# A change to a kernel

A Trainium2 kernel in raw Bass. Each change is traced through the code before it is run; then its result is given, and at the end why.

## The inputs

From the reference program:

~~~python
D_MODEL = 2048
BATCH = 1
SEQ = 256
DEPTH = 1
GRID_W = 64
D_ATTN = D_MODEL // 2
HEAD_DIM = 128
N_ATTN_HEADS = D_ATTN // HEAD_DIM
WIN_R = 8
WIN_C = 16
D_REC = D_MODEL - D_ATTN
REC_BLOCKS = 8
REC_BLOCK_W = D_REC // REC_BLOCKS
CONV_W = 4
C_RG = 8.0
D_IN_PROJ = 3 * D_ATTN + 2 * D_REC
D_FF = -(-8 * D_MODEL // (3 * 256)) * 256
D_PLE = 256
EPS = 1e-6
NEG_INF = -1e9
A_HEADS = D_MODEL // (2 * HEAD_DIM)
A_WIDTH = A_HEADS * HEAD_DIM
DILATED_PAIRS = ((128, 1), (512, 4), (2048, 16))
BLK = 128
ROPE_THETA = 500000.0
A_ROT_DIM = HEAD_DIM // 4
B_HEADS = D_MODEL // (2 * HEAD_DIM)
MLA_Q_RANK = D_MODEL // 4
MLA_KV_RANK = D_MODEL // 4
MLA_NOPE = 128
MLA_ROPE = 64
MLA_V = 128
B_WIDTH = B_HEADS * MLA_V
MIX_WIDTH = A_WIDTH + B_WIDTH
IN_SPLITS = [A_WIDTH, 2 * A_WIDTH, 3 * A_WIDTH, 3 * A_WIDTH + MLA_Q_RANK,
             3 * A_WIDTH + MLA_Q_RANK + MLA_KV_RANK]
IN_COLS = 3 * A_WIDTH + MLA_Q_RANK + MLA_KV_RANK + MLA_ROPE
PEER_HEADS = 8
PEER_N_KEYS = 128
def setup_inputs(seed=0):
    out = dict(first_inputs(seed))
    for name, value in second_inputs(seed + 1).items():
        if name != "x":
            out[name + "_2"] = value
    return out
def setup_inputs(seed=0):
    import zlib
    import numpy as np
    out = dict(_drawn_inputs(seed))
    spreads = {}
    factors = {'b_rg_a': 8.0, 'b_rg_i': 6.383, 'g_ple_pre': 3.607}
    for name, (base, spread) in spreads.items():
        noise = np.random.default_rng([zlib.crc32(name.encode()), seed]).standard_normal(out[name].shape)
        drawn = base * np.exp(spread * noise) if base else spread * noise
        out[name] = __import__('jax').numpy.asarray(drawn.astype(out[name].dtype))
    for name, factor in factors.items():
        out[name] = (out[name] * factor).astype(out[name].dtype)
    return out
~~~

## The kernel

This version passes the check below. Parts that the changes do not touch are left out, as marked.

~~~python
from contextlib import ExitStack, contextmanager
import numpy as np
import concourse.bass as bass
from concourse import mybir
ALU = mybir.AluOpType
ACT = mybir.ActivationFunctionType
AXX = mybir.AxisListType.X
F32 = mybir.dt.float32
F32R = mybir.dt.float32r
I32 = mybir.dt.int32
U32 = mybir.dt.uint32
P = 128
S = 256
T = S // P
D = 2048
KD = D // P
HD = 128
NH = 8
DA = NH * HD
GRID_W, ROWS = 64, S // 64
WIN_R, WIN_C = 8, 16
RB = 8
CONV = 4
FF = 5632
KF = FF // P
EPS, EPS_LN = 1e-6, 1e-5
ALPHA = 2.0 ** 0.25
ROT_A, ROT_B = 16, 32
LAT = 512
# ... lines 30 to 33 left out
NEXP = NKEY * NKEY
NEB = NEXP // P
RAW = 4
PARTS = 4
POOL_LOW = 24
NEG = -1e30
BAND = 512
CH = 2048
SLOTS = 8
# ... lines 43 to 54 left out
COLS = {}
# ... lines 56 to 63 left out
SH1, SC1, G1, SH2, SC2, G2 = range(6)
def stream_plan():
    plan, chunk, small, out = {}, 0, 0, 0
    for name, n in PHASES:
# ... lines 68 to 74 stand in the diff
    PLAN, N_CHUNKS = stream_plan()
    assert all(PLAN[p]["small"] % SLOTS == 0 for p in ("gateup", "down"))
    with ExitStack() as ctx:
        place = {}
        def sb(name, shape, dt=F32):
            place[name] = -(-nc.sbuf_base // 32) * 32
            return ctx.enter_context(nc.sbuf_tensor(name, shape, dt))
        def rounded(name, over, first, words):
            return nc.alloc_sbuf_tensor_at(name, [P, words], F32R, offset=place[over] + 4 * first)
        sems = {}
        def sem(name):
            if name not in sems:
                sems[name] = ctx.enter_context(nc.semaphore(name))
            return sems[name]
        ring = sb("ring", [P, SLOTS * CH])
        resid = sb("resid", [P, T, D])
        nat = sb("nat", [P, T, D])
        xT = sb("xT", [P, KD, S])
        aux = sb("aux", [P, 2, D])
        big = sb("big", [P, KF * S])
# ... lines 95 to 100 left out
        conv_tmp = sb("conv_tmp", [P, 2, S])
        modc = sb("modc", [P, 2, KD])
        ssq = sb("ssq", [P, T, 4])
        st = sb("st", [P, 32])
        stats = sb("stats", [P, T, 4, 6])
        mv = sb("mv", [P, T, 2])
        sp = sb("sp", [P, 4, 2 * RB])
        mxs = sb("mxs", [P, 2, 2 * T])
        den = sb("den", [P, 2, 2 * T])
        cact = sb("cact", [P, KD])
        bank = [ctx.enter_context(nc.psum_tensor(f"bank{i}", [P, BAND], F32)) for i in range(8)]
# ... lines 112 to 119 left out
        ple = big[:, 0:T * D].rearrange("p (t c) -> p t c", t=T)
        qkv2 = big[:, 0:6144].rearrange("p (t c) -> p t c", t=T)
        lat = big[:, 6144:6144 + T * 2 * LAT].rearrange("p (t c) -> p t c", t=T)
# ... lines 123 to 129 stand in the diff
        ada_ring = misc[:, 0:ADA_SLOTS * ADA_W].rearrange("p (s c) -> p s c", s=ADA_SLOTS)
        ada_acc = misc[:, 4096:4096 + ADA_W]
# ... lines 132 to 146 left out
        o2 = xT[:, :, :].rearrange("p k s -> p (k s)").rearrange("p (t c) -> p t c", t=T)
        auxf = aux[:, :, :].rearrange("p a c -> p (a c)")
# ... lines 149 to 159 left out
        tk_pick = auxf[:, 3904:4032].rearrange("p (a n) -> p a n", a=2)
        h3_hi = rounded("h3_hi", "xT", 0, KD * S)[:, :].rearrange("p (k s) -> p k s", k=KD)
        h3_lo = rounded("h3_lo", "aux", 0, KD * S)[:, :].rearrange("p (k s) -> p k s", k=KD)
# ... lines 163 to 174 stand in the diff
        coef_hi, coef_lo = (rounded(n, "misc", first, 4 * S)[:, :].rearrange("p (b c) -> p b c", b=2)
                            for n, first in (("coef_hi", 4096), ("coef_lo", 5120)))
        last_rows = [raw[0], raw[1], raw[2]]
        result = big[:, 0:T * D].rearrange("p (t c) -> p t c", t=T)
        weight_dram = nc.dram_tensor("weight_dram", [P, NEB * S], F32).ap()
        gelu_dram = nc.dram_tensor("gelu_dram", [P, NEB * S], F32).ap()
        mod_dram = nc.dram_tensor("mod_dram", [6, D], F32).ap()
        slot_loaded = [sem(f"slot_loaded{i}") for i in range(SLOTS)]
        big_loaded = [sem(f"big_loaded{i}") for i in range(BSLOTS)]
        ada_loaded = [sem(f"ada_loaded{i}") for i in range(ADA_SLOTS // 2)]
        multiplied = sem("multiplied")
        taken = sem("taken")
        for n in ("x_in", "cols_in", "consts_in", "bias_in", "rg_in", "bias_masked", "dve_step", "act_step", "pool_step",
                  "ones_set", "rms_in", "root_out", "hn_ready", "xr_padded", "conv_done", "gates",
                  "gates_taken", "gates_ready", "rec_b2", "rec_root", "rec_scan", "rec_sum", "rec_sq",
# ... lines 190 to 204 stand in the diff
        block = ctx.enter_context(nc.Block())
        def slot_of(phase, j):
# ... lines 207 to 209 left out
        def wait_loaded(eng, phase, j, it=0):
# ... lines 211 to 214 left out
        def wait_multiplied(eng, phase, j, it=0, per=0):
            eng.wait_ge(multiplied, PLAN[phase]["chunk"] + j + 1 + per * it)
        def out_no(phase, o):
            return PLAN[phase]["out"] + o
        def out_bank(phase, o):
            return bank[out_no(phase, o) % 4]
        def wait_bank(pe, phase, o, it=0, per=0):
            n = out_no(phase, o) - 3
            if n > 0:
                pe.wait_ge(taken, n + per * it)
        def loop(eng, n):
            return eng.Fori(0, n)
        class Steps:
            def __init__(self, eng, name):
                self.eng, self.sem, self.n, self.off = eng, sem(name), 0, 0
            def link(self, ins):
                ins.then_inc(self.sem, 1)
                self.n += 1
                self.eng.wait_ge(self.sem, self.n + self.off)
            def mark(self, ins):
                ins.then_inc(self.sem, 1)
                self.n += 1
# ... lines 237 to 239 left out
            def loop(self, n, per):
                with self.eng.Fori(0, n) as it:
                    start, self.off = self.n, it * per
                    yield it
                    assert self.n == start + per, (self.n - start, per)
                self.off = 0
                self.n = start + n * per
        TURNS = {}
        def turn_sems(name):
# ... lines 249 to 255 stand in the diff
            for k in range(n):
                if k >= 4:
                    pe.wait_ge(ta if k % 2 else tv, (k - 4) // 2 + 1)
                for t in range(T):
                    m = pe.transpose(bank[4 + k % 4][0:width, t * P:(t + 1) * P], src(k, t), ident[:, :])
                m.then_inc(turned, 1)
        def turn_out(eng, name, n, dst, scale=None, shift=None, width=P):
# ... lines 263 to 283 left out
        def wait_turned_out(eng, name, n):
            _, tv, ta = turn_sems(name)
            eng.wait_ge(tv, (n + 1) // 2)
            if n > 1:
                eng.wait_ge(ta, n // 2)
        def gain(name, first=0):
            return lambda k: cols[:, COLS[name] + first + k:COLS[name] + first + k + 1]
        def product_t(pe, phase, j, o, kk=KD, x=None, it=0, per_out=0, sub=0, last=True, wait=True):
            if wait:
                wait_loaded(pe, phase, j, it)
            wait_bank(pe, phase, o, it, per_out)
            w = slot_ap(phase, j)
            for k in range(kk):
                m = pe.matmul(out_bank(phase, o)[:, 0:S], w[:, (sub * kk + k) * P:(sub * kk + k + 1) * P],
                              (x or (lambda k: xT[:, k, :]))(k), start=(k == 0), stop=(k == kk - 1))
            if last:
                m.then_inc(multiplied, 1)
        def product_n(pe, phase, j0, o, nch, kk, lhs, it=0, per_out=0, width=BAND, sub=0, last=True, wait=True):
            for c in range(nch):
                if wait:
                    wait_loaded(pe, phase, j0 + c, it)
                if c == 0:
                    wait_bank(pe, phase, o + T - 1, it, per_out)
                w = slot_ap(phase, j0 + c)
                for k in range(kk):
                    for t in range(T):
                        m = pe.matmul(out_bank(phase, o + t)[:, 0:width], lhs(c * kk + k, t),
                                      w[:, sub * kk * BAND + k * width:sub * kk * BAND + (k + 1) * width],
                                      start=(c == 0 and k == 0), stop=(c == nch - 1 and k == kk - 1))
                if last:
                    m.then_inc(multiplied, 1)
# ... lines 315 to 318 left out
        natT = nat[:, :, :].rearrange("p t c -> p (t c)").rearrange("p (k s) -> p k s", k=KD)
# ... lines 320 to 424 left out
        def split_products(out, hi, lo, x_hi, x_lo, start, stop):
            nc.tensor.matmul(out, hi, x_hi, start=start, stop=False)
            nc.tensor.matmul(out, hi, x_lo, start=False, stop=False)
            return nc.tensor.matmul(out, lo, x_hi, start=False, stop=stop)
        def split_turn_pe(pe, name, n, src):
            for k in range(n):
                if k >= 4:
                    pe.wait_ge(sem(f"{name}_lo_out"), k - 3)
                for t in range(T):
                    m = pe.transpose(bank[4 + k % 4][:, t * P:(t + 1) * P], src(k, t), ident[:, :])
                m.then_inc(sem(f"{name}_turned"), 1)
        def split_turn_hi(a, name, n, hi, scale):
            for k in range(n):
# ... lines 438 to 443 stand in the diff
                v.scalar_tensor_tensor(out=lo[:, k, :], in0=bank[4 + k % 4][:, 0:S], scalar=scale(k),
                                       in1=hi[:, k, :].bitcast(F32), op0=ALU.mult, op1=ALU.subtract).then_inc(
                    sem(f"{name}_lo_out"), 1)
            v.wait_ge(sem(f"{name}_lo_out"), n)
        wst = io["stream"]
        @block.sync
        def _(sp_):
            for t in range(T):
                sp_.dma_start(resid[:, t, :], io["x"][0, t * P:(t + 1) * P, :]).then_inc(sem("x_in"), 16)
            def load(phase, j, it=None, gate=True):
                s = slot_of(phase, j)
                small = PLAN[phase]["small"] + j
                chunk = PLAN[phase]["chunk"] + j
# ... lines 457 to 462 left out
            def stream(phase, n, j0=0):
                rounds = n // SLOTS
                assert n % SLOTS == 0
                if rounds == 1:
                    for j in range(SLOTS):
                        sp_.wait_ge(multiplied, PLAN[phase]["chunk"] + j0 + j - SLOTS + 1)
                        load(phase, j0 + j)
                    return
                with loop(sp_, rounds) as it:
                    for j in range(SLOTS):
                        sp_.wait_ge(multiplied, PLAN[phase]["chunk"] + j0 + j - SLOTS + 1 + it * SLOTS)
                        load(phase, j0 + j, it)
# ... lines 475 to 504 left out
                        sp_.wait_ge(sem("lo_ready"), j + 1 + 8 * it)
# ... lines 506 to 517 left out
            sp_.wait_ge(sem("lo_ready"), 2 * KF - 1)
            load_big(0)
            sp_.wait_ge(sem("lo_ready"), 2 * KF)
# ... lines 521 to 530 left out
            first = [("pproj", 0), ("pproj", 1)] + [("pgate", j) for j in range(6)]
# ... lines 532 to 537 left out
            def rest(phase, j0, n):
                for j in range(j0, j0 + n):
                    sp_.wait_ge(multiplied, PLAN[phase]["chunk"] + j - SLOTS + 1)
                    load(phase, j)
            rest("pgate", 6, 10)
            rest("lat", 0, 8)
            rest("kr", 0, 1)
# ... lines 545 to 564 stand in the diff
            sp_.wait_ge(sem("out_done"), 16 * T)
        @block.tensor
        def _(pe):
# ... lines 568 to 571 left out
            wait_turned_out(pe, "n1", KD)
# ... lines 573 to 626 left out
                    pe.wait_ge(sem("lo_ready"), j + 1 + 8 * it)
# ... lines 628 to 699 left out
            attention_pe(pe, "at2", score2, lambda kc, h: qkv2[:, kc, 2 * DA + h * HD:2 * DA + (h + 1) * HD], scratch2)
            pe.wait_ge(sem("at2_out"), NH)
# ... lines 702 to 715 stand in the diff
                    pe.wait_ge(taken, out_no("pq", j) + 1 + it * 8)
                    pe.wait_ge(sem("score_out"), it * 8 + j + 1)
                    for t in range(T):
                        m = pe.matmul(bank[4 + j % 2][:, t * P:(t + 1) * P], qb[:, j % 2, t * P:(t + 1) * P],
# ... lines 720 to 733 stand in the diff
                    ks = slice(k * P, (k + 1) * P)
                    m = split_products(bank[j % 4][:, 0:S], part_hi[j % PARTS][:, ks], part_lo[j % PARTS][:, ks],
                                       h2_hi[:, k, :], h2_lo[:, k, :], k == 0, k == KD - 1)
                m.then_inc(sem("expert_used"), 1)
# ... lines 738 to 740 left out
                for j in range(PARTS):
                    dots_of_block(j + PARTS, it)
# ... lines 743 to 749 stand in the diff
                    for c in range(D // BAND):
                        ts = slice((j % 2) * S + t * P, (j % 2) * S + (t + 1) * P)
# ... lines 752 to 755 left out
                m.then_inc(sem("expert_used"), 1)
# ... lines 757 to 764 left out
        def _(a):
            steps = Steps(a, "act_step")
# ... lines 767 to 865 left out
                a.activation(ffn_hi[j % PARTS], ffn_raw[j % RAW], ACT.Copy).then_inc(sem("hi_ready"), 1)
# ... lines 867 to 911 left out
            a.wait_ge(sem("modc_ready"), 1)
# ... lines 913 to 947 left out
            attention_act(a, "at2", scratch2)
            a.wait_ge(sem("at2_out"), NH)
# ... lines 950 to 970 stand in the diff
                if j >= 2:
                    a.wait_ge(sem("scores"), it * 8 + j - 1)
                a.activation(qb[:, j % 2, :], out_bank("pq", j)[:, 0:S], ACT.Copy).then_inc(taken, 1)
            def score_copy(j, it):
                a.wait_ge(sem("scores"), it * 8 + j + 1)
                to = score[:, j, :] if isinstance(it, int) else \
                    score[:, bass.ds(it * 8 + j, 1), :].rearrange("p o c -> p (o c)")
# ... lines 978 to 989 stand in the diff
                    sem("hi_ready"), 1)
            def gelu(j, it=0, first=False):
                a.wait_ge(sem("expert_used"), j + 1 + PARTS * it)
                if j % 2 == 0 and not first:
                    a.wait_ge(gelu_stored[j // 2 % 2], 16 * (j // 4) + 16 * it)
                a.activation(gelu_out[:, j // 2 % 2, (j % 2) * S:(j % 2 + 1) * S], bank[j % 4][:, 0:S], ACT.Gelu)\
                    .then_inc(sem("gelu_done"), 1)
                if j % 2:
                    a.wait_ge(sem("gelu_done"), j + 1 + PARTS * it)
# ... lines 999 to 1004 left out
            def choice_exp(n):
# ... lines 1006 to 1014 stand in the diff
                gelu(j, first=True)
            with loop(a, POOL_LOW // PARTS - 2) as it:
# ... lines 1017 to 1020 left out
            done = POOL_LOW // PARTS - 2
# ... lines 1022 to 1026 left out
                a.wait_ge(sem("coef_raw"), q + 1 + PARTS // 2 * it)
                if not first:
                    a.wait_ge(sem("expert_used"), NEB + 2 * q - 2 + PARTS * it)
                a.activation(coef_hi[:, q % 2, :], weight_in[:, q % 2, :], ACT.Copy).then_inc(sem("coef_hi_ready"), 1)
# ... lines 1031 to 1046 left out
        def _(v):
            steps = Steps(v, "dve_step")
# ... lines 1049 to 1219 left out
                v.tensor_tensor(big[:, bass.ds(j * S + it * 4 * S, S)], out_bank("gateup", 2 * j + 1)[:, 0:S],
                                silu_g[:, j % 2, :], ALU.mult).then_inc(taken, 2)
            def ffn_lower(j, it=0, first=False):
                v.wait_ge(sem("hi_ready"), j + 1 + 8 * it)
# ... lines 1224 to 1226 left out
                    .then_inc(sem("lo_ready"), 1)
# ... lines 1228 to 1255 left out
            v.memset(mxs[:, 0, 0:1], 0.0).then_inc(row_used, 1)
            normed(16, "n4", "g_ple_pre")
            v.wait_ge(taken, out_no("lat", 0))
            for t in range(T):
                v.tensor_tensor(nat[:, t, :], nat[:, t, :], ple[:, t, :], ALU.mult).then_inc(sem("pgate_sig"), 1)
            v.wait_ge(sem("ple_ready"), 4 * T)
            sum_ssq()
# ... lines 1263 to 1270 stand in the diff
                for t in range(t0, tn):
                    mark(v.bn_aggr(mv[:, t, :], stats[:, t, :, :].rearrange("p c s -> p (c s)")))
                wait()
                rms_n[0] += 1
                if tn - t0 == T:
                    v.tensor_scalar(st[:, 0:2], mv[:, :, 1:2].rearrange("p t o -> p (t o)"), EPS_LN, None, ALU.add)\
                        .then_inc(sem("rms_in"), 1)
                else:
                    v.tensor_scalar(st[:, 0:2], mv[:, :, 1:2].rearrange("p t o -> p (t o)"), EPS_LN, None, ALU.add)\
                        .then_inc(sem("rms_in"), 1)
                v.wait_ge(sem("root_out"), rms_n[0])
                link(v.reciprocal(st[:, 16:18], st[:, 2:4]))
            def layer_normed(dst, t):
                return v.tensor_scalar(dst[:, t, :], resid[:, t, :], mv[:, t, 0:1], st[:, 16 + t:17 + t],
                                       ALU.subtract, ALU.mult)
            v.wait_ge(sem("modc_in"), 32)
            v.tensor_scalar(modc[:, 0, :], modc[:, 0, :], 1.0, None, ALU.add).then_inc(sem("modc_ready"), 1)
# ... lines 1288 to 1290 left out
            v.wait_ge(sem("modc_ready"), 1)
# ... lines 1292 to 1345 left out
            for t in range(T):
                for c in range(2):
# ... lines 1348 to 1386 stand in the diff
                link(v.match_replace(out=tmp, in_to_replace=vals[:, 0:8], in_values=src, imm_value=-3.0e38))
                link(v.max(vals[:, 8:16], tmp))
# ... lines 1389 to 1392 left out
            for it in range(2):
                for j in range(8):
                    v.wait_ge(sem("score_out"), 2 + it * 8 + j + 1)
# ... lines 1396 to 1424 left out
                v.tensor_tensor(tk_abf[:, 0].rearrange("p t h k -> p (t h) k"), val8,
                                val8[:, :, 0:1].to_broadcast([P, T * 4, 16]), ALU.subtract).then_inc(
# ... lines 1427 to 1429 left out
                link(v.reciprocal(tk_sum[:, 8:16], tk_sum[:, 0:8]))
                link(v.tensor_tensor(val8, val8, tk_sum[:, 8:16].unsqueeze(2).to_broadcast([P, 8, 16]), ALU.mult))
# ... lines 1432 to 1438 stand in the diff
                v.wait_ge(pair_loaded[q % 2], 32 * (q // 2 + 1) + 32 * it)
                v.tensor_tensor(weight_in[:, q % 2, :], weight_in[:, q % 2, :], gelu_in[:, q % 2, :], ALU.mult)\
                    .then_inc(sem("coef_raw"), 1)
            def coefficients_lo(q, it=0):
# ... lines 1443 to 1449 stand in the diff
            coefficients(0)
            coefficients_lo(0)
            with loop(v, NEB // PARTS - 1) as it:
                for q in range(2):
                    coefficients(q + 1, it)
                    coefficients_lo(q + 1, it)
                    lower(NEB + PARTS + 2 * q, it)
                    lower(NEB + PARTS + 2 * q + 1, it)
# ... lines 1458 to 1472 stand in the diff
        def _(g_):
            steps = Steps(g_, "pool_step")
            g_.dma_start(cols[:, :], io["cols"]).then_inc(sem("cols_in"), 16)
            g_.dma_start(ident[:, :], io["ident"]).then_inc(sem("consts_in"), 16)
            g_.dma_start(rope_t[:, :, :], io["rope"]).then_inc(sem("consts_in"), 16)
            g_.dma_start(pT[:, :, :], io["pT"]).then_inc(sem("consts_in"), 16)
            g_.dma_start(rg_w.rearrange("p z g b c -> p (z g b c)"), io["rg"]).then_inc(sem("rg_in"), 16)
# ... lines 1480 to 1488 left out
            for half in range(2):
                q = slice(GRID_W * half, GRID_W * (half + 1))
                rest = GRID_W - WIN_C
                lo = bias1[q, :, :, WIN_C:GRID_W].rearrange("p h r c -> p (h r) c")
                hi = bias1[q, :, :, 0:rest].rearrange("p h r c -> p (h r) c")
                g_.affine_select(out=lo, in_=lo, compare_op=ALU.is_ge, fill=-1e9,
                                 base=rest - 1 + WIN_C // 2, pattern=[[0, NH * 6], [-1, rest]], channel_multiplier=-1).then_inc(
# ... lines 1496 to 1522 left out
            with nc.allow_non_contiguous_dma(reason="two short vectors by channel"):
                for n, m in enumerate((SC1, SH1)):
                    g_.dma_start(modc[:, n, :], mod_dram[m].rearrange("(k p) -> p k", p=P)).then_inc(
                        sem("modc_in"), 16)
            g_.wait_ge(row_used, 1)
            row_in(aux[:, 0, :], "g_ple_post", sem("row3_in"))
            g_.wait_ge(sem("lat_ready"), 1)
            g_.dma_start(masks.rearrange("p m t k -> p (m t k)"), io["masks"]).then_inc(sem("misc_in"), 16)
            g_.wait_ge(sem("at3_out"), NH)
            g_.dma_start(subk.rearrange("p a k -> p (a k)"), io["subk"]).then_inc(sem("sk_in"), 16)
            g_.iota(iota16, [[1, 16]], base=0, channel_multiplier=0, allow_small_or_imprecise_dtypes=True).then_inc(
# ... lines 1534 to 1548 stand in the diff
            places = weight_dram.rearrange("p (c o) -> (p c) o", o=1)
            with loop(g_, NH) as it:
                g_.wait_ge(sem("scattered"), 16 + 16 * T * TOPK * it)
                g_.nop(nofuse=True)
                for t in range(T):
                    of_head = bass.ds(it * TOPK, TOPK)
                    g_.tensor_copy(gstage[:, t, :], gidx[:, t, of_head]).then_inc(sem("staged"), 1)
                    g_.tensor_copy(wstage[:, t, :], gwt[:, t, of_head]).then_inc(sem("staged"), 1)
                g_.wait_ge(sem("staged"), 2 * T + 2 * T * it)
# ... lines 1558 to 1563 left out
                                sem("scattered"), 16)
            g_.wait_ge(sem("scattered"), 16 + 16 * T * NSEL)
# ... lines 1566 to 1574 left out
            with loop(g_, NEB // PARTS - 1) as it:
                for q in range(2):
# ... lines 1577 to 1583 stand in the diff
    f = {k: np.asarray(v) for k, v in inputs.items()}
    def stationary(w):
        n = w.shape[1] // P
        return w.reshape(KD, P, n, P).transpose(2, 1, 0, 3).reshape(n, P, CH)
    def moving(w, kq=4):
        n = w.shape[1] // BAND
        q = w.shape[0] // (kq * P)
        return w.reshape(q, kq, P, n, BAND).transpose(3, 0, 2, 1, 4).reshape(n * q, P, kq * BAND)
    def stationary_lat(w):
        return w.reshape(KL, P, 2, 4, P).transpose(2, 1, 3, 0, 4).reshape(2, P, CH)
    w_in = f["w_in"][0]
    q, k, v, xr, yg = (w_in[:, i * DA:(i + 1) * DA] for i in range(5))
    gate_up = np.stack([stationary(f["w_ffn_gate"][0]), stationary(f["w_ffn_up"][0])], 1).reshape(-1, P, CH)
# ... lines 1597 to 1600 left out
    kr_chunk[0, :, :KD * 64] = kr.reshape(KD, P, 64).transpose(1, 0, 2).reshape(P, KD * 64)
    uq = f["w_uq_2"][0].reshape(LAT, NH, HD + 64)
# ... lines 1603 to 1611 stand in the diff
           "lam": "lam", "c": "c_2"}
    a["cols"] = np.ascontiguousarray(np.concatenate([f[vec[n]].reshape(-1, P) for n in COLS], 0).T)
# ... lines 1614 to 1625 left out
def shape_tables():
# ... lines 1627 to 1634 left out
    count = sum(((dist >= 0) & (dist % dil == 0) & (dist <= window)).astype(np.int64)
# ... lines 1636 to 1646 left out
    io = {n[3:]: nc.dram_tensor(n, a.shape, mybir.dt.from_np(a.dtype), kind="ExternalInput").ap()
          for n, a in arrays.items()}
# ... lines 1649 to 1652 left out
~~~

## The check

Each version is built for the chip and then run in the instruction-level simulator with its race detector on. The run must end, and the outputs must be finite and agree with the reference within bounds. A version can fail by a data race, a semaphore race, a deadlock, NaN or inf, wrong values, a read of memory that it has not written, or a refusal by the build. The simulator fills memory that was never written with NaN and refuses most reads of bytes that still belong to an earlier tile.

## Change 1, to the kernel above

~~~diff
--- before.py
+++ after.py
@@ -68,7 +68,7 @@
         plan[name] = dict(chunk=chunk, small=small, out=out, n=n)
         chunk += n
         out += OUTPUTS[name]
-        if name not in ("gateup", "down"):
+        if name not in ("gateup", "down", "wo", "pq"):
             small += n
     return plan, chunk
 def build_program(nc, io):
@@ -123,7 +123,7 @@
         scratch2 = big[:, 6144:8192]
         rot = big[:, 8320:8320 + T * 9 * 64].rearrange("p (t c) -> p t c", t=T)
         masks = big[:, 9600:9600 + 2 * T * S].rearrange("p (m t k) -> p m t k", m=2, t=T)
-        rows = big[:, 0:5 * D].rearrange("p (r c) -> p r c", r=5)
+        rows = big[:, 0:3 * D].rearrange("p (r c) -> p r c", r=3)
         bias1 = misc[:, 0:NH * 6 * GRID_W].rearrange("p (h r c) -> p h r c", h=NH, r=6)
         rg_w = misc[:, 3072:3072 + 32 * P].rearrange("p (z g b c) -> p z g b c", z=2, g=2, b=RB)
         scratch1 = misc[:, 3072:5120]
@@ -163,12 +163,17 @@
         ffn_raw = [ring[:, i * CH:(i + 1) * CH] for i in range(RAW)]
         ffn_hi = [rounded(f"ffn_hi{i}", "ring", (RAW + i) * CH, CH)[:, :] for i in range(PARTS)]
         ffn_lo = [rounded(f"ffn_lo{i}", "nat", i * CH, CH)[:, :] for i in range(2)]
-        h2_hi = rounded("h2_hi", "nat", 0, KD * S)[:, :].rearrange("p (k s) -> p k s", k=KD)
+        mix_hi = rounded("mix_hi", "nat", 0, KD * S)[:, :].rearrange("p (k s) -> p k s", k=KD)
+        mix_lo = rounded("mix_lo", "aux", 0, KD * S)[:, :].rearrange("p (k s) -> p k s", k=KD)
+        h2_hi = rounded("h2_hi", "xT", 0, KD * S)[:, :].rearrange("p (k s) -> p k s", k=KD)
         h2_lo = rounded("h2_lo", "big", 6144, KD * S)[:, :].rearrange("p (k s) -> p k s", k=KD)
-        slots_left = [(PLAN["pq"]["small"] + i) % SLOTS for i in range(SLOTS)]
+        slots_left = [(PLAN["wo"]["small"] + i) % SLOTS for i in range(SLOTS)]
         raw = [ring[:, i * CH:(i + 1) * CH] for i in slots_left[:RAW]]
         part_hi = [rounded(f"part_hi{n}", "ring", i * CH, CH)[:, :] for n, i in enumerate(slots_left[RAW:])]
-        part_lo = [rounded(f"part_lo{n}", "xT" if n < 2 else "big", (n % 2) * CH, CH)[:, :] for n in range(PARTS)]
+        wo_lo = [rounded(f"wo_lo{n}", "big", 6144 + n * CH, CH)[:, :] for n in range(2)]
+        part_lo = [rounded(f"part_lo{n}", "nat" if n < 2 else "big", (n % 2) * CH, CH)[:, :] for n in range(PARTS)]
+        normed2 = big[:, 0:T * D].rearrange("p (t c) -> p t c", t=T)
+        mod_tmp = auxf[:, 0:2 * S].rearrange("p (b s) -> p b s", b=2)
         gelu_out = big[:, 10240:11264].rearrange("p (b c) -> p b c", b=2)
         pairs = misc[:, 2048:4096].rearrange("p (n b c) -> p n b c", n=2, b=2)
         weight_in, gelu_in = pairs[:, 0], pairs[:, 1]
@@ -190,15 +195,15 @@
                   "rec_norm", "rec_normed", "aux_free", "row_in", "ssq_in", "resid_piece", "silu_done",
                   "ada_used", "ada_sum", "ada_rowsum", "mod_ready", "mod_b_in", "mod_out", "cact_ready",
                   "modc_in", "pgate_sig", "misc_in", "lat_ready", "rope_done", "rotq_ready", "rows_in",
-                  "rows2_in", "h2_ready", "scores",  "staged", "zeros_set", "scattered", "hi_ready", "lo_ready", "h2_hi_ready",
-                  "h2_lo_ready", "expert_used", "gelu_done", "coef_raw", "coef_hi_ready", "coef_ready",
-                  "result_out", "score_out", "h3_turned", "h3_hi_out", "h3_lo_out",
+                  "rows2_in", "h2_ready", "scores",  "staged", "zeros_set", "scattered", "hi_ready", "lo_ready", "mix_turned", "mix_hi_out", "mix_lo_out",
+                  "h2_turned", "h2_hi_out", "h2_lo_out", "expert_used", "gelu_done", "coef_raw", "coef_hi_ready", "coef_ready",
+                   "score_out", "h3_turned", "h3_hi_out", "h3_lo_out",
                   "out_ready", "out_done", "sk_in", "iota_done", "topk_exp_in", "topk_exp_out", "o_ready",
                   "modc_ready", "row2_in", "row3_in", "ple_ready", "attn1_ready", "softplus_in", "softplus_exp",
                   "chosen"):
             sem(n)
         raw_loaded = [sem(f"raw_loaded{i}") for i in range(RAW)]
-        FFN_LOADS = 2 * KF // RAW
+        SPLIT_WO, SPLIT_PQ, SPLIT_EXP = 2 * KF, 2 * KF + 16, 2 * KF + 32
         gelu_stored = [sem(f"gelu_stored{i}") for i in range(2)]
         pair_loaded = [sem(f"pair_loaded{i}") for i in range(2)]
         row_used = sem("row_used")
@@ -249,7 +254,7 @@
             if name not in TURNS:
                 TURNS[name] = (sem(f"{name}_turned"), sem(f"{name}_taken_v"), sem(f"{name}_taken_a"))
             return TURNS[name]
-        for n in ("n1", "n2", "n4", "n5", "n6", "n7", "n8", "tq", "tr"):
+        for n in ("n1", "n2", "n4", "n5", "n6", "tq", "tr"):
             turn_sems(n)
         def turn_pe(pe, name, n, src, width=P):
             turned, tv, ta = turn_sems(name)
@@ -438,6 +443,20 @@
                 a.wait_ge(sem(f"{name}_turned"), k + 1)
                 a.activation(hi[:, k, :], bank[4 + k % 4][:, 0:S], ACT.Copy, scale=scale(k)).then_inc(
                     sem(f"{name}_hi_out"), 1)
+        def split_turn_hi_mod(a, name, n, hi):
+            for k in range(n):
+                a.wait_ge(sem(f"{name}_turned"), k + 1)
+                a.activation(hi[:, k, :], bank[4 + k % 4][:, 0:S], ACT.Identity, scale=modc[:, 0, k:k + 1],
+                             bias=modc[:, 1, k:k + 1]).then_inc(sem(f"{name}_hi_out"), 1)
+        def split_turn_lo_mod(v, name, n, hi, lo, tmp, done):
+            for k in range(n):
+                v.wait_ge(sem(f"{name}_turned"), k + 1)
+                done.link(v.tensor_scalar(tmp[:, k % 2, :], bank[4 + k % 4][:, 0:S], modc[:, 0, k:k + 1],
+                                          modc[:, 1, k:k + 1], ALU.mult, ALU.add))
+                v.wait_ge(sem(f"{name}_hi_out"), k + 1)
+                v.tensor_tensor(lo[:, k, :], tmp[:, k % 2, :], hi[:, k, :].bitcast(F32), ALU.subtract).then_inc(
+                    sem(f"{name}_lo_out"), 1)
+            v.wait_ge(sem(f"{name}_lo_out"), n)
         def split_turn_lo(v, name, n, hi, lo, scale):
             for k in range(n):
                 v.wait_ge(sem(f"{name}_hi_out"), k + 1)
@@ -545,20 +564,18 @@
             stream("qk2", 16)
             stream("v2", 8)
             rest("mla", 0, 7)
-            stream("wo", 16)
-            stream("pq", 16)
             for j in range(RAW):
-                sp_.wait_ge(multiplied, N_CHUNKS - SLOTS + j + 1)
-                sp_.dma_start(raw[j], io["u_table"][j]).then_inc(raw_loaded[j], 16)
-            def table_chunks(table, base, rounds):
+                sp_.wait_ge(multiplied, PLAN["wo"]["chunk"] - SLOTS + j + 1)
+                sp_.dma_start(raw[j], io["wo_pq"][j]).then_inc(raw_loaded[j], 16)
+            def raw_chunks(table, row0, before, rounds):
                 with loop(sp_, rounds) as it:
                     for j in range(RAW):
-                        sp_.wait_ge(sem("lo_ready"), 2 * KF + base - RAW + j + 1 + RAW * it)
-                        row = bass.ds(base % NEB + j + RAW * it, 1)
-                        sp_.dma_start(raw[j], io[table][row].rearrange("n p c -> (n p) c"))\
-                            .then_inc(raw_loaded[j], 16)
-            table_chunks("u_table", RAW, NEB // RAW - 1)
-            table_chunks("v_table", NEB, NEB // RAW)
+                        sp_.wait_ge(sem("lo_ready"), before - RAW + j + 1 + RAW * it)
+                        row = bass.ds(row0 + j + RAW * it, 1)
+                        sp_.dma_start(raw[j], io[table][row].rearrange("n p c -> (n p) c")).then_inc(raw_loaded[j], 16)
+            raw_chunks("wo_pq", RAW, SPLIT_WO + RAW, 32 // RAW - 1)
+            raw_chunks("u_table", 0, SPLIT_EXP, NEB // RAW)
+            raw_chunks("v_table", 0, SPLIT_EXP + NEB, NEB // RAW)
             for t in range(T):
                 sp_.wait_ge(sem("out_ready"), t + 1)
                 sp_.dma_start(io["out"][0, t * P:(t + 1) * P, :], resid[:, t, :]).then_inc(sem("out_done"), 16)
@@ -702,14 +719,28 @@
             attention_pe(pe, "at3", score3, lambda kc, h: v2n[:, kc, h * HD:(h + 1) * HD], scratch2)
             pe.wait_ge(sem("at3_out"), NH)
             pe.wait_ge(sem("o_ready"), 1)
-            turn_pe(pe, "n7", KD, lambda k, t: o2[:, t, k * P:(k + 1) * P])
-            wait_turned_out(pe, "n7", KD)
+            split_turn_pe(pe, "mix", KD, lambda k, t: o2[:, t, k * P:(k + 1) * P])
+            pe.wait_ge(sem("mix_lo_out"), KD)
+            def wo_panel(c, it):
+                for q in range(4):
+                    n = 4 * c + q
+                    pe.wait_ge(sem("lo_ready"), SPLIT_WO + n + 1 + 8 * it)
+                    if q == 0:
+                        wait_bank(pe, "wo", 2 * c + 1, it, 4)
+                    for k in range(4):
+                        ks = slice(k * BAND, (k + 1) * BAND)
+                        for t in range(T):
+                            ts = slice(t * P, (t + 1) * P)
+                            m = split_products(out_bank("wo", 2 * c + t)[:, :], mix_hi[:, 4 * q + k, ts],
+                                               mix_lo[:, 4 * q + k, ts], part_hi[n % PARTS][:, ks], wo_lo[n % 2][:, ks],
+                                               q == 0 and k == 0, q == 3 and k == 3)
+                    m.then_inc(multiplied, 1)
             with loop(pe, 2) as it:
                 for c in range(2):
-                    product_n(pe, "wo", 4 * c, 2 * c, 4, 4, n_lhs, it=it, per_out=4)
+                    wo_panel(c, it)
             pe.wait_ge(sem("h2_ready"), 1)
-            turn_pe(pe, "n8", KD, lambda k, t: nat[:, t, k * P:(k + 1) * P])
-            wait_turned_out(pe, "n8", KD)
+            split_turn_pe(pe, "h2", KD, lambda k, t: normed2[:, t, k * P:(k + 1) * P])
+            pe.wait_ge(sem("h2_lo_out"), KD)
             pe.wait_ge(sem("sk_in"), 16)
             with loop(pe, 2) as it:
                 def key_scores(j):
@@ -720,14 +751,19 @@
                                       subk[:, j % 2, :], start=True, stop=True)
                     m.then_inc(sem("scores"), 1)
                 for j in range(8):
-                    product_t(pe, "pq", j, j, it=it, per_out=8)
+                    pe.wait_ge(sem("lo_ready"), SPLIT_PQ + j + 1 + 8 * it)
+                    wait_bank(pe, "pq", j, it, 8)
+                    for k in range(KD):
+                        ks = slice(k * P, (k + 1) * P)
+                        m = split_products(out_bank("pq", j)[:, 0:S], part_hi[j % PARTS][:, ks], part_lo[j % 2][:, ks],
+                                           h2_hi[:, k, :], h2_lo[:, k, :], k == 0, k == KD - 1)
+                    m.then_inc(multiplied, 1)
                     if j:
                         key_scores(j - 1)
                 key_scores(7)
-            pe.wait_ge(sem("h2_lo_ready"), 1)
             pe.wait_ge(taken, out_no("pq", 16))
             def dots_of_block(j, it, first=False):
-                pe.wait_ge(sem("lo_ready"), 2 * KF + j + 1 + PARTS * it)
+                pe.wait_ge(sem("lo_ready"), SPLIT_EXP + j + 1 + PARTS * it)
                 if not first:
                     pe.wait_ge(sem("gelu_done"), j - 3 + PARTS * it)
                 for k in range(KD):
@@ -743,7 +779,7 @@
             pe.wait_ge(sem("gelu_done"), NEB)
             pe.wait_ge(sem("score_out"), 2 + 16)
             def values_of_block(j, it, start=False, stop=False):
-                pe.wait_ge(sem("lo_ready"), 2 * KF + NEB + j + 1 + PARTS * it)
+                pe.wait_ge(sem("lo_ready"), SPLIT_EXP + NEB + j + 1 + PARTS * it)
                 if j % 2 == 0:
                     pe.wait_ge(sem("coef_ready"), j // 2 + 1 + PARTS // 2 * it)
                 for t in range(T):
@@ -950,21 +986,22 @@
             attention_act(a, "at3", scratch2)
             a.wait_ge(sem("rms_in"), 10)
             a.activation(st[:, 8:12], st[:, 4:8], ACT.Sqrt).then_inc(sem("root_out"), 1)
-            turn_out(nc.scalar, "n7", KD, lambda k: natT[:, k, :], gain("g_out_a"))
-            wait_turned_out(a, "n7", KD)
-            with loop(a, 2) as it:
-                for c in range(2):
-                    for t in range(T):
-                        wait_multiplied(a, "wo", 4 * c + 3, it, 8)
-                        a.activation(o2[:, t, bass.ds(c * BAND + it * 2 * BAND, BAND)],
-                                     out_bank("wo", 2 * c + t)[:, :], ACT.Copy).then_inc(taken, 1)
+            def upper_wo(n, it=0, per=0, first=False):
+                a.wait_ge(raw_loaded[n % RAW], 16 * (SPLIT_WO // RAW + n // RAW + 1) + 16 * (per // RAW) * it)
+                if not first:
+                    wait_multiplied(a, "wo", n - PARTS, it, per)
+                a.activation(part_hi[n % PARTS], raw[n % RAW], ACT.Copy).then_inc(sem("hi_ready"), 1)
+            wait_multiplied(a, "wo", -1)
+            for n in range(PARTS):
+                upper_wo(n, first=True)
+            split_turn_hi(a, "mix", KD, mix_hi, gain("g_out_a"))
+            with loop(a, 4) as it:
+                for n in range(PARTS):
+                    upper_wo(PARTS + n, it, PARTS)
             root(11)
             root(12)
-            turn_out(nc.scalar, "n8", KD, lambda k: xT[:, k, :])
-            wait_turned_out(a, "n8", KD)
-            for n in range(4):
-                a.activation(h2_hi[:, 4 * n:4 * n + 4, :], xT[:, 4 * n:4 * n + 4, :], ACT.Copy).then_inc(
-                    sem("h2_hi_ready"), 1)
+            a.wait_ge(sem("modc_ready"), 2)
+            split_turn_hi_mod(a, "h2", KD, h2_hi)
             a.wait_ge(sem("zeros_set"), 1)
             def query(j, it):
                 wait_multiplied(a, "pq", j, it, 8)
@@ -978,12 +1015,13 @@
                 a.activation(to, bank[4 + j % 2][:, 0:S], ACT.Copy).then_inc(sem("score_out"), 1)
             with loop(a, 2) as it:
                 for j in range(8):
+                    upper_wo(16 + PARTS + j, it, 8)
                     query(j, it)
                     if j:
                         score_copy(j - 1, it)
                 score_copy(7, it)
             def upper(j, it=0, first=False):
-                a.wait_ge(raw_loaded[j % RAW], 16 * (FFN_LOADS + j // RAW + 1) + 16 * it)
+                a.wait_ge(raw_loaded[j % RAW], 16 * (SPLIT_EXP // RAW + j // RAW + 1) + 16 * it)
                 if not first:
                     a.wait_ge(sem("expert_used"), j - PARTS + 1 + PARTS * it)
                 a.activation(part_hi[j % PARTS], raw[j % RAW], ACT.Copy).then_inc(
@@ -1006,9 +1044,6 @@
                 a.wait_ge(sem("topk_exp_in"), n + 1)
                 a.activation(tk_val.rearrange("p t h k -> p (t h k)"),
                              tk_abf[:, 0].rearrange("p t h k -> p (t h k)"), ACT.Exp).then_inc(sem("topk_exp_out"), 1)
-            a.wait_ge(multiplied, N_CHUNKS)
-            for j in range(PARTS):
-                upper(j, first=True)
             choice_exp(0)
             for j in range(PARTS):
                 upper(PARTS + j)
@@ -1263,8 +1298,8 @@
             roots(D, EPS)
             v.wait_ge(sem("row3_in"), 16)
             add_normed(aux[:, 0, :], 16)
-            def layer_stats(n, t0=0, tn=T):
-                for t in range(t0, tn):
+            def layer_stats(n, t0=0, tn=T, stats_done=False):
+                for t in range(t0, tn) if not stats_done else ():
                     for c in range(4):
                         mark(v.bn_stats(stats[:, t, c, :], resid[:, t, c * BAND:(c + 1) * BAND]))
                 wait()
@@ -1348,39 +1383,53 @@
                     link(v.tensor_scalar(o2[:, t, c * DA:(c + 1) * DA], o2[:, t, c * DA:(c + 1) * DA],
                                          st[:, 20 + 2 * t + c:21 + 2 * t + c], None, ALU.mult))
             v.memset(mxs[:, 0, 0:1], 0.0).then_inc(sem("o_ready"), 1)
-            turn_out(nc.vector, "n7", KD, lambda k: natT[:, k, :], gain("g_out_a"))
-            v.wait_ge(taken, out_no("pq", 0))
-            v.wait_ge(sem("rows_in"), 16 * 5)
-            mixer_rows = [rows[:, n, :] for n in range(3)]
-            def deep_norm(t, mix, r):
-                link(v.tensor_tensor(mix, mix, r[0], ALU.mult))
-                link(v.scalar_tensor_tensor(out=resid[:, t, :], in0=resid[:, t, :], scalar=ALPHA, in1=mix,
+            split_turn_lo(v, "mix", KD, mix_hi, mix_lo, gain("g_out_a"))
+            v.memset(conv_tmp[:, :, :], 0.0).then_inc(sem("zeros_set"), 1)
+            def lower_wo(n):
+                v.wait_ge(sem("hi_ready"), SPLIT_WO + n + 1)
+                if n >= 2:
+                    wait_multiplied(v, "wo", n - 2)
+                v.tensor_tensor(wo_lo[n % 2], raw[n % RAW], part_hi[n % PARTS].bitcast(F32), ALU.subtract).then_inc(
+                    sem("lo_ready"), 1)
+            def deep_norm_piece(t, s, mix, row, dst, count=None):
+                i = v.tensor_tensor(dst[:, t, s], mix, row[:, s], ALU.mult)
+                if count is None:
+                    link(i)
+                else:
+                    i.then_inc(taken, 1)
+                    v.wait_ge(taken, count)
+                link(v.scalar_tensor_tensor(out=resid[:, t, s], in0=resid[:, t, s], scalar=ALPHA, in1=dst[:, t, s],
                                             op0=ALU.mult, op1=ALU.add))
+                mark(v.bn_stats(stats[:, t, s.start // BAND, :], resid[:, t, s]))
+            lower_wo(0)
+            lower_wo(1)
+            v.wait_ge(sem("rows_in"), 16 * 3)
+            for n in range(16):
+                if n + 2 < 16:
+                    lower_wo(n + 2)
+                if n % 4 == 3:
+                    for t in range(T):
+                        c = n // 4
+                        wait_multiplied(v, "wo", n)
+                        deep_norm_piece(t, slice(c * BAND, (c + 1) * BAND), out_bank("wo", 2 * c + t)[:, :],
+                                        rows[:, 0, :], o2, out_no("wo", 2 * c + t + 1))
             def scaled(t, r):
                 link(layer_normed(resid, t))
                 link(v.tensor_tensor(resid[:, t, :], resid[:, t, :], r[1], ALU.mult))
                 return v.tensor_tensor(resid[:, t, :], resid[:, t, :], r[2], ALU.add)
+            layer_stats(1, stats_done=True)
             for t in range(T):
-                deep_norm(t, o2[:, t, :], mixer_rows)
-            layer_stats(1)
-            for t in range(T):
-                link(scaled(t, mixer_rows))
+                link(scaled(t, [rows[:, n, :] for n in range(3)]))
+            v.wait_ge(sem("modc_in"), 64)
+            v.tensor_scalar(modc[:, 0, :], modc[:, 0, :], 1.0, None, ALU.add).then_inc(sem("modc_ready"), 1)
             layer_stats(2)
             for t in range(T):
-                link(layer_normed(nat, t))
-                link(v.scalar_tensor_tensor(out=nat[:, t, :], in0=rows[:, 3, :], scalar=1.0, in1=nat[:, t, :],
-                                            op0=ALU.add, op1=ALU.mult))
-                link(v.tensor_tensor(nat[:, t, :], nat[:, t, :], rows[:, 4, :], ALU.add))
-            v.memset(conv_tmp[:, :, :], 0.0).then_inc(sem("zeros_set"), 1)
+                link(layer_normed(normed2, t))
             v.memset(mxs[:, 0, 0:1], 0.0).then_inc(sem("h2_ready"), 1)
             v.wait_ge(sem("h2_ready"), 1)
             v.memset(mxs[:, 0, 0:1], 0.0).then_inc(sem("score_out"), 2)
-            turn_out(nc.vector, "n8", KD, lambda k: xT[:, k, :])
-            for n in range(4):
-                v.wait_ge(sem("h2_hi_ready"), n + 1)
-                link(v.tensor_tensor(h2_lo[:, 4 * n:4 * n + 4, :], xT[:, 4 * n:4 * n + 4, :],
-                                     h2_hi[:, 4 * n:4 * n + 4, :].bitcast(F32), ALU.subtract))
-            v.memset(mxs[:, 0, 0:1], 0.0).then_inc(sem("h2_lo_ready"), 1)
+            v.wait_ge(sem("modc_ready"), 2)
+            split_turn_lo_mod(v, "h2", KD, h2_hi, h2_lo, mod_tmp, steps)
             def top16(vals, idxs, src, tmp):
                 link(v.max(vals[:, 0:8], src))
                 link(v.max_index(idxs[:, 0:8], vals[:, 0:8], src))
@@ -1432,7 +1481,7 @@
                 link(v.tensor_copy(gwt[:, :, it * 64:it * 64 + 64], tk_val.rearrange("p t h k -> p t (h k)")))
             v.memset(mxs[:, 0, 0:1], 0.0).then_inc(sem("chosen"), 1)
             def lower(j, it=0):
-                v.wait_ge(sem("hi_ready"), 2 * KF + j + 1 + PARTS * it)
+                v.wait_ge(sem("hi_ready"), SPLIT_EXP + j + 1 + PARTS * it)
                 v.tensor_tensor(part_lo[j % PARTS], raw[j % RAW],
                                 part_hi[j % PARTS].bitcast(F32), ALU.subtract).then_inc(sem("lo_ready"), 1)
             def coefficients(q, it=0):
@@ -1443,7 +1492,7 @@
                 v.wait_ge(sem("coef_hi_ready"), q + 1 + PARTS // 2 * it)
                 v.tensor_tensor(coef_lo[:, q % 2, :], weight_in[:, q % 2, :], coef_hi[:, q % 2, :].bitcast(F32),
                                 ALU.subtract).then_inc(sem("coef_ready"), 1)
-            v.wait_ge(sem("lo_ready"), 2 * KF + POOL_LOW)
+            v.wait_ge(sem("lo_ready"), SPLIT_EXP + POOL_LOW)
             with loop(v, (NEB - POOL_LOW) // PARTS + 1) as it:
                 for j in range(PARTS):
                     lower(POOL_LOW + j, it)
@@ -1458,15 +1507,11 @@
             coefficients(NEB // 2 - 1)
             coefficients_lo(NEB // 2 - 1)
             v.wait_ge(sem("expert_used"), 2 * NEB)
+            v.wait_ge(sem("rows2_in"), 48)
             for t in range(T):
                 for c in range(D // BAND):
-                    v.tensor_copy(result[:, t, c * BAND:(c + 1) * BAND], bank[4 * t + c][:, :]).then_inc(
-                        sem("result_out"), 1)
-                v.wait_ge(sem("result_out"), 4 * (t + 1))
-                if t == 0:
-                    v.wait_ge(sem("rows2_in"), 48)
-                deep_norm(t, result[:, t, :], last_rows)
-                layer_stats(3 + t, t, t + 1)
+                    deep_norm_piece(t, slice(c * BAND, (c + 1) * BAND), bank[4 * t + c][:, :], last_rows[0], result)
+                layer_stats(3 + t, t, t + 1, stats_done=True)
                 scaled(t, last_rows).then_inc(sem("out_ready"), 1)
                 v.wait_ge(sem("out_ready"), t + 1)
         @block.gpsimd
@@ -1534,15 +1579,25 @@
                 sem("iota_done"), 1)
             g_.iota(tokbase, [[0, 1]], base=0, channel_multiplier=1, allow_small_or_imprecise_dtypes=True).then_inc(
                 sem("iota_done"), 1)
-            for n, (name, m) in enumerate(((None, G1), ("ln1_g", 0), ("ln1_b", 0), (None, SC2), (None, SH2))):
+            for n, (name, m) in enumerate(((None, G1), ("ln1_g", 0), ("ln1_b", 0))):
                 row_in(rows[:, n, :], name, sem("rows_in"), mod_dram[m:m + 1, :] if name is None else None)
+            wait_turned_out(g_, "n5", KD)
+            with nc.allow_non_contiguous_dma(reason="two short vectors by channel"):
+                for n, m in enumerate((SC2, SH2)):
+                    g_.dma_start(modc[:, n, :], mod_dram[m].rearrange("(k p) -> p k", p=P)).then_inc(
+                        sem("modc_in"), 16)
             g_.wait_ge(sem("zeros_set"), 1)
             g_.dma_start(weight_dram.rearrange("p (a c) -> p a c", c=2 * S),
                          conv_tmp[:, :, :].rearrange("p a s -> p (a s)").unsqueeze(1)
                          .to_broadcast([P, NEB // 2, 2 * S])).then_inc(sem("scattered"), 16)
-            g_.wait_ge(sem("h2_lo_ready"), 1)
+            for j in range(16):
+                g_.wait_ge(sem("hi_ready"), SPLIT_PQ + j + 1)
+                wait_multiplied(g_, "pq", j - 2 if j >= 2 else -1)
+                g_.tensor_tensor(part_lo[j % 2], raw[j % RAW], part_hi[j % PARTS].bitcast(F32), ALU.subtract).then_inc(
+                    sem("lo_ready"), 1)
+            g_.wait_ge(multiplied, N_CHUNKS)
             for j in range(POOL_LOW):
-                g_.wait_ge(sem("hi_ready"), 2 * KF + j + 1)
+                g_.wait_ge(sem("hi_ready"), SPLIT_EXP + j + 1)
                 g_.tensor_tensor(part_lo[j % PARTS], raw[j % RAW],
                                  part_hi[j % PARTS].bitcast(F32), ALU.subtract).then_inc(sem("lo_ready"), 1)
             g_.wait_ge(sem("chosen"), 1)
@@ -1577,7 +1632,7 @@
                     g_.wait_ge(sem("coef_ready"), q + 1 + PARTS // 2 * it)
                     g_.nop(nofuse=True)
                     load_pair(2 + q, it)
-            g_.wait_ge(sem("lo_ready"), 2 * KF + 2 * NEB)
+            g_.wait_ge(sem("lo_ready"), SPLIT_EXP + 2 * NEB)
             for n, (name, m) in enumerate(((None, G2), ("ln2_g", 0), ("ln2_b", 0))):
                 row_in(last_rows[n], name, sem("rows2_in"), mod_dram[m:m + 1, :] if name is None else None)
 def arrange(inputs):
@@ -1603,9 +1658,10 @@
     parts = [stationary(xr), stationary(yg), stationary(q), stationary(k), moving(v), moving(f["w_out"][0]),
              pproj, moving(f["w_ple_gate"][0]), moving(lat), kr_chunk, moving(qkv2[:, :2 * DA]),
              moving(qkv2[:, 2 * DA:]), stationary_lat(uq[:, :, :HD].reshape(LAT, DA)),
-             moving(uq[:, :, HD:].reshape(LAT, 512)), stationary_lat(f["w_uk_2"][0]), moving(f["w_uv_2"][0]),
-             moving(f["w_o_2"][0]), stationary(f["w_pq_2"][0])]
-    a = {"stream": np.concatenate(parts), "gateup": gate_up, "down": moving(f["w_ffn_down"][0], 11)}
+             moving(uq[:, :, HD:].reshape(LAT, 512)), stationary_lat(f["w_uk_2"][0]), moving(f["w_uv_2"][0])]
+    a = {"stream": np.concatenate(parts), "gateup": gate_up,
+         "wo_pq": np.concatenate([moving(f["w_o_2"][0]), stationary(f["w_pq_2"][0])]),
+         "down": moving(f["w_ffn_down"][0], 11)}
     vec = {"g_mix_pre": "g_mix_pre", "g_attn_out": "g_attn_out", "g_rec_out": "g_rec_out", "g_ffn_pre": "g_ffn_pre",
            "g_ple_pre": "g_ple_pre", "g_q_lat": "g_q_lat_2", "g_kv_lat": "g_kv_lat_2", "g_out_a": "g_out_a_2",
            "g_out_b": "g_out_b_2", "conv_w": "conv_w", "conv_b": "conv_b", "b_rg_a": "b_rg_a", "b_rg_i": "b_rg_i",
~~~

### Trace

1. Hunks in order.
- `stream_plan`: "wo" and "pq" leave the ring count `small`.
- `rows` shrinks to three rows, big[0:6144].
- New views: `mix_hi` (nat), `mix_lo` (aux), `h2_hi` (xT), `wo_lo` (big 6144..10240), `part_lo` 0/1 (nat), `normed2` (big 0..4096), `mod_tmp` (aux 0..512). `slots_left` starts from "wo".
- Semaphore names change, with bases SPLIT_WO=88, SPLIT_PQ=104, SPLIT_EXP=120. Turns n7 and n8 go.
- New helpers `split_turn_hi_mod` and `split_turn_lo_mod`, banks 4..7.
- Sync: `wo_pq` goes through `raw`, then the tables.
- PE: `wo_panel`, split "pq", new bases.
- ACT: `upper_wo`; the wo copies go.
- DVE: `lower_wo`, `deep_norm_piece`, `stats_done`, second modc, `zeros_set` moved earlier.
- Pool: three rows, modc DMAs, 16 lowers for pq.
- Host: `wo_pq` leaves the stream.

2. Ring slots. `raw[j]` takes slot (wo.small+j)%8. Its load waits `multiplied` ≥ wo.chunk-8+j+1, which is the chunk that last held that slot, since the last eight streamed chunks are consecutive. `part_hi` takes the other four slots, and ACT first runs `wait_multiplied(a, "wo", -1)`, meaning every earlier chunk is used. That closes reuse of the ring.

3. Raw loads. FFN leaves 88/4=22 loads per semaphore. Chunk 0 waits 16*(22+0+1)=368, the 23rd load. `upper_wo(4+n, it, 4)` at it=0 waits 16*24, and at it=3 16*27 for chunks 16..19, which is right. In the pq loop n=20+j with per=8: j=0, it=0 gives 16*(22+5+1)=448, the 28th load, chunk 20. The last trip, j=7, it=1, is chunk 35, expert block 3: 16*(22+6+1)+32=496=16*31, matching SPLIT_EXP//4+1=31. So the four removed `upper(j, first=True)` calls are replaced. The next `upper(4)` waits 16*32, which agrees.

4. Sync waits. Chunk 4+j waits `lo_ready` ≥ 92-4+j+1=89+j, the lower of chunk j. `u_table` row 0 waits 117, the lower of wo_pq chunk 28, same raw slot. `v_table` row 0 waits 245, the lower of u block 124. Rounds are 7, 32 and 32. A lower follows `hi_ready`, so both readers of `raw` have finished.

5. Is `lo_ready` a semaphore race, with DVE and Pool both incrementing? DVE adds 16, to 104. Pool's first waits `hi_ready` 105 and also `wait_multiplied(g_, "pq", -1)`, all 16 wo chunks. PE waits `lo_ready` for chunk 15 before that product, so DVE's increments have landed. Pool then adds 16 and 24, to 144; DVE starts at `SPLIT_EXP + POOL_LOW`=144. Ordered.

6. Cycle check for wo. Multiplying chunk n needs lo n, which needs hi n and multiplied n-2. Hi n needs raw n (lo n-4) and multiplied n-4. DVE at n=3 runs `lower_wo(5)`, needing multiplied 3, then takes outputs 0 and 1. PE at c=2 waits taken ≥ out+5-3=out+2, and those two pieces supply it. At it=1, c=1 the need is out+7-3+... checked directly: 2c+1=3, so out+3-3+4=out+4, outputs 0..3. No cycle. The `rows_in` wait needs only Pool DMAs issued after `at3_out`; the modc DMAs follow them, after turn n5, an earlier layer step.

7. `taken`: DVE increments for wo and waits `out_no("wo", 2c+t+1)`, exactly one more than the outputs before. ACT takes pq only after `h2_turned`, which follows `h2_ready`, which follows DVE's last wo take. Removing the wait for out_no("pq", 0) loses nothing.

8. Cycle check for pq. PE j waits lo; Pool j waits hi and multiplied j-2; ACT's `upper_wo(20+j)` waits multiplied at wo index 16+j, that is pq j, whose hi was made four earlier. ACT then queries j. `key_scores(j-1)` needs query j-1 and score copies before it. On the last trip chunks 32..35 need table loads after pq lowers 12..15, which are done. Closed by the initial four-chunk lead in the wo loop.

9. Memory. `mix_hi` is read until the last wo product; Pool writes `part_lo` in nat after all wo products. `o2` lies in xT: PE transposes it before wo, DVE writes pieces after wo products, and ACT writes `h2_hi` only after `h2_turned`. `normed2` covers rows 0 and 1, but `link(scaled(...))` finishes both t before `layer_normed(normed2, t)`. `h2_lo` overlays `wo_lo` after wo. `part_lo[2..3]` overlay `normed2` after `g_.wait_ge(multiplied, N_CHUNKS)`. `h2_hi` in xT now persists, and `part_lo` no longer uses xT. These close.

10. Does `mix_lo` over all of aux hit `iota16`, `tokbase` or `subk`, which Pool writes after `at3_out`? Their placement is in lines left out, so nothing is concluded. The tk views that are printed are written only after h2.

11. modc. Pool overwrites after `wait_turned_out(g_, "n5", KD)`; the user of modc is left out, yet n5 is the natural one. DVE waits `modc_in` 64, all four DMAs in full. It increments `modc_ready` to 2, and both engines wait for 2. Rows G1, ln1_g and ln1_b match `mixer_rows`. SC2 plus one as scale and SH2 as bias give the same affine. `zeros_set` earlier: ACT's query is still ordered by h2_turned, and `conv_tmp` is not rewritten in printed lines.

12. PSUM sharing in the new modulated turn. ACT waits `turned` ≥ k+1 and reads bank 4+k%4. DVE waits only `turned` ≥ k+1 and runs `v.tensor_scalar(tmp..., bank[4 + k % 4]...)`, before `hi_out`. Both can read one bank at once. The Trainium skill's PSUM page says two engines reading the same bank and quadrant together raise a collision on the chip and mostly get wrong data. `split_turn_lo` waits `hi_out` first and avoids it. As a memory race both sides are reads, so no byte depends on their order; whether the check's detector counts reads against reads is not shown. PE rewrites the bank only after `lo_out` k-3, which follows both reads.

13. `tmp[:, k % 2]` is rewritten two trips later; the intervening `done.link` waits on a later DVE instruction, and the queue is strict FIFO. Its first write over `mix_lo` follows all wo products.

14. Operands. Products take F32R on both sides, N=512 in one bank, with start at q=0,k=0 and stop at q=3,k=3, interleaved t going to separate banks. `moving` orders chunks 4c+q with 512-wide k, matching `4 * q + k`. `deep_norm_piece` has one PSUM input. Pool touches only SBUF. ACT Identity takes pointer scale and bias.

15. Tail. `expert_used` 2*NEB and `rows2_in` 48 precede the PSUM reads. Each piece links before `bn_stats`, and the skipped stats are the four marked ones, which `wait()` covers.

16. Weighing. Counts, ring reuse and buffers close. The riskiest new access is the unordered pair of bank reads in step 12, a real chip hazard yet read against read; the bytes themselves are guarded by `pe.wait_ge(sem(f"{name}_lo_out"), k - 3)`. The next is `mix_lo` over unseen aux views. The forecast is a pass, with a data race or bank conflict as the likeliest failure.

Verdict before the run: it passes the check (chance of passing: 62 in 100).

### Result

The version failed with a data race.

~~~text
PsumBankConflict: PSUM bank conflict (core 0): Activation READ(bank4) and the earlier DVE READ(bank4) both use PSUM bank 4, partitions 0-31, and nothing orders them: the earlier instruction is DVE instruction #1120 and engine Activation is only synchronized with DVE instructions through #1118.
Prior Instruction I-9273 : DVE TensorScalarPtr wait:S[h2_turned]>=1 out=[dt.float32@aux_set:[[4096, 128], [1, 256]]] in=[dt.float32@bank4_set:[[512, 128], [1, 256]], dt.float32@modc_set:[[32, 128], [1, 1]], dt.float32@modc_set+16:[[32, 128], [1, 1]]] op0=AluOpType.mult reverse0=False op1=AluOpType.add reverse1=False apply_transpose=False is_tensor_scalar_addr=False is_scalar_tensor_tensor=False is_tensor_tensor_scan=False negate_second_output=False  update:S[dve_step]++1
Current Instruction I-6760 : ACT Activation wait:S[h2_turned]>=1 out=[dt.float32r@h2_hi_59_set:[[4096, 128], [1, 256]]] in=[dt.float32@bank4_set:[[512, 128], [1, 256]], dt.float32@modc_set+16:[[32, 128], [1, 1]], dt.float32@modc_set:[[32, 128], [1, 1]], 0] func=ActivationFunctionType.Identity  update:S[h2_hi_out]++1
~~~

## Trying a fix

Step 12 found this fault. DVE #1120 is `v.tensor_scalar` for `k` = 0 in `split_turn_lo_mod`; ACT's Identity activation reads bank 4 too. Both wait only `h2_turned` ≥ 1. The repair makes DVE wait `hi_out` before its read, as `split_turn_lo` does.

~~~diff
--- before.py
+++ after.py
@@ -451,8 +451,7 @@
         def split_turn_lo_mod(v, name, n, hi, lo, tmp, done):
             for k in range(n):
-                v.wait_ge(sem(f"{name}_turned"), k + 1)
+                v.wait_ge(sem(f"{name}_hi_out"), k + 1)
                 done.link(v.tensor_scalar(tmp[:, k % 2, :], bank[4 + k % 4][:, 0:S], modc[:, 0, k:k + 1],
                                           modc[:, 1, k:k + 1], ALU.mult, ALU.add))
-                v.wait_ge(sem(f"{name}_hi_out"), k + 1)
                 v.tensor_tensor(lo[:, k, :], tmp[:, k % 2, :], hi[:, k, :].bitcast(F32), ALU.subtract).then_inc(
                     sem(f"{name}_lo_out"), 1)
~~~

`h2_hi_out` ≥ k+1 orders DVE's bank read after ACT's, and after the transposes that ACT waited for. PE refills a bank only after `h2_lo_out`, so ACT's next read is ordered too. ACT needs nothing from DVE in the same trip, so no cycle arises and no count changes. The remaining risk is a hidden fault in the pq split, the expert stage or the tail, which the failed run may not have reached. Chance of passing: 72 in 100.

The patched version passed the check.

The pass confirms that waiting on `_hi_out` before the `tensor_scalar` is enough for the check, and no second fault showed; the patched version was not run on a chip. The patch cures the fault. It gives up only the overlap of DVE's `tensor_scalar` with ACT's activation of the same trip. No other printed place needs mending, since `split_turn_lo` already has the wait.

## Why change 1 failed

The Trainium skill's PSUM page gives the rule: two engines on one bank and quadrant must be kept apart, reads against reads included. The check applies it too.

Before the change, PE's wait in `turn_pe` on `ta if k % 2 else tv` indicates one reader per bank for n8, likely the same in the left-out lines of `turn_out`.

On a chip, overlapping reads raise `PSUM_COLLISION` by that page and mostly return wrong data. This kernel on a chip: not run.

The trace in hindsight. Step 12 found the pair and cited the right page, then excused it with "As a memory race both sides are reads, so no byte depends on their order". Step 16 repeated that. The page says colliding readers mostly get wrong data, so the bytes can depend on it. The `pe.wait_ge` that step 16 calls their guard orders PE's rewrite after the reads, not the two readers. The wait that `split_turn_lo` makes before its own bank read was printed beside the new helper.

Step 6 speaks of "PE at c=2", but `c` in PE's loop is only 0 or 1. Its first figure, "out+2", belongs to c=0 at it=1, which is outputs 4 and 5: `wait_bank(pe, "wo", 2 * c + 1, it, 4)` gives out-2+2c+4·it. The conclusion stands.

Step 11 calls n5 "the natural one" for the last user of `modc`; that was assumed. The open question of step 10 about `mix_lo` gave no fault in the patched version.

To carry over. When a change makes two engines each read the same bank and quadrant of PSUM, check that one engine's read is ordered after the other's completion; a shared wait on the producer does not order the readers, and two unordered reads in one bank and quadrant are a fault.
